# A change to a kernel

A Trainium2 kernel in raw Bass for eight cores. Each change is traced through the code before it is run; then its result is given, and at the end why.

## The inputs

From the reference program:

~~~python
D_MODEL = 2048
BATCH = 4
SEQ = 4096
DEPTH = 1
PLE_DIM = 256
D_FF = 4 * D_MODEL
EPS = 1e-6
GLA_HEADS = 4
GLA_KEY_W = D_MODEL // 4
GLA_VAL_W = D_MODEL // 2
GLA_DK = GLA_KEY_W // GLA_HEADS
GLA_DV = GLA_VAL_W // GLA_HEADS
GATE_RANK = 16
GATE_TAU = 16.0
CHUNK = 64
SB_W = D_MODEL // 2
SB_DH = 128
SB_HEADS = SB_W // SB_DH
SB_BLOCK = 128
IN_SPLITS = (GLA_KEY_W, GLA_KEY_W, GLA_VAL_W, GATE_RANK, GLA_VAL_W,
             SB_W, SB_W, SB_W, D_MODEL, D_MODEL)
IN_W = sum(IN_SPLITS)
kernel_name = "hybrid_gla_stickbreaking_gated_block"
def setup_inputs(seed: int = 0) -> dict:
    key = jax.random.key(seed)
    ks = jax.random.split(key, 20)
    def w(k, shape, fan_in):
        return jax.random.normal(k, shape, jnp.float32) * (fan_in ** -0.5)
    def gain(k, n):
        return 1.0 + 0.02 * jax.random.normal(k, (DEPTH, n), jnp.float32)
    return {
        "x": jax.random.normal(ks[0], (BATCH, SEQ, D_MODEL), jnp.float32),
        "p": jax.random.normal(ks[1], (DEPTH, BATCH, SEQ, PLE_DIM), jnp.float32),
        "norm_mix_pre": gain(ks[2], D_MODEL),
        "norm_mix_post": gain(ks[3], D_MODEL),
        "w_in": w(ks[4], (DEPTH, D_MODEL, IN_W), D_MODEL),
        "w_gate_up": w(ks[5], (DEPTH, GATE_RANK, GLA_KEY_W), GATE_RANK),
        "b_gate": 0.1 * jax.random.normal(ks[6], (DEPTH, GLA_KEY_W), jnp.float32),
        "gla_norm": gain(ks[7], GLA_DV),
        "w_branch_gla": w(ks[8], (DEPTH, GLA_VAL_W, D_MODEL), GLA_VAL_W),
        "w_branch_sb": w(ks[9], (DEPTH, SB_W, D_MODEL), SB_W),
        "w_out": w(ks[10], (DEPTH, D_MODEL, D_MODEL), D_MODEL),
        "norm_mlp_pre": gain(ks[11], D_MODEL),
        "norm_mlp_post": gain(ks[12], D_MODEL),
        "w_mlp_up": w(ks[13], (DEPTH, D_MODEL, D_FF), D_MODEL),
        "w_mlp_down": w(ks[14], (DEPTH, D_FF, D_MODEL), D_FF),
        "norm_ple": gain(ks[15], D_MODEL),
        "w_ple_gate": w(ks[16], (DEPTH, D_MODEL, D_MODEL), D_MODEL),
        "w_ple_proj": w(ks[17], (DEPTH, PLE_DIM, D_MODEL), PLE_DIM),
    }
~~~

## The kernel

This version passes the check below. Parts that the changes do not touch are left out, as marked.

~~~python
import numpy as np
import concourse.bass as bass
import concourse.mybir as mybir
from concourse.bass_utils import run_bass_kernel_spmd
from contextlib import ExitStack
from dataclasses import dataclass
F32 = mybir.dt.float32
BF16 = mybir.dt.bfloat16
AF = mybir.ActivationFunctionType
ALU = mybir.AluOpType
EPS = 1e-6
NSLOT = 5
SCALE = float(128 ** -0.5)
G_PRE, G_POST, G_MPRE, G_MPOST, G_PLE, G_GLA = 0, 16, 32, 48, 64, 80
NA = 24
class Marks:
    def __init__(self, nc, es, table):
        self.nc = nc
        self.es = es
        self.table = table
        self.made = {}
        self.handles = {}
        self.count = {}
    def handle(self, sem):
        if sem not in self.handles:
            self.handles[sem] = self.es.enter_context(self.nc.semaphore(sem))
        return self.handles[sem]
    def tick(self, sem, *events, by=1):
        self.count[sem] = self.count.get(sem, 0) + by
        for ev in events:
            self.made[ev] = (sem, self.count[sem])
        return self.handle(sem), by
    def at(self, *event):
        if self.table is None:
            return None, 0
        return self.table[event]
class Engine:
    def __init__(self, e, marks):
        self.e = e
        self.marks = marks
        self.seen = {}
    def wait_ge(self, sem, val):
        if sem is None or self.seen.get(sem, 0) >= val:
            return
        self.seen[sem] = val
        self.e.wait_ge(self.marks.handle(sem), val)
# ... lines 47 to 70 left out
    def __init__(self):
        self.uses = [0] * 8
        self.turn = [0] * 8
        self.n = 0
        self.held = set()
    def take(self, pool):
        b = min((b for b in pool if b not in self.held), key=lambda b: self.turn[b])
        self.uses[b] += 1
        self.touch(b)
        return b, self.uses[b]
    def touch(self, b):
        self.n += 1
        self.turn[b] = self.n
# ... lines 84 to 88 left out
    out, done, k = [], 0.0, 0
    resting = False
    for it in base:
# ... lines 92 to 113 left out
    for it in base:
# ... lines 115 to 130 left out
class Plan:
    def __init__(self):
        self.panels = []
        self.steps = []
        self.loads = []
        self.items = []
    def dense(self, kind, J, t, c, pans=(), q=0, atoms=4, u=16.0):
        x = Chunk(kind, J, t, c, pans=tuple(pans), q=q, atoms=atoms)
        return [Item("mm", u / atoms, J, t, c, a, x) for a in range(atoms)]
    def prep(self, J, t):
        return [Item("xprep", 0, J, t, f) for f in range(8)] + [Item("rstd_x", 6.0, J, t)]
    def two(self, kind, name, g, J, t, **kw):
        p = (name, g)
        return self.dense(kind, J, t, 2 * (g % 8 if name in ("up", "dn") else g), pans=(p,), **kw) + self.dense(kind, J, t, 2 * (g % 8 if name in ("up", "dn") else g) + 1, pans=(p,), **kw)
    def tm_half(self, kind, name, half, J, t):
        out = []
        for blk in range(4):
            out.extend(self.dense(kind, J, t, 4 * half + blk, pans=((name, 2 * half), (name, 2 * half + 1))))
        return out
    def proj_head(self, J, t):
        own = t == 1
        L = []
# ... lines 153 to 169 left out
    def proj_tail(self, J, t):
        L = []
        for g in range(4):
            L += self.two("sk", "sk", g, J, t)
        for half in range(2):
            L += self.tm_half("sv", "sv", half, J, t)
        if t == 1:
            for g in range(4):
                L += self.two("sq", "sq", g, J, t)
        return L
    def gla(self, J):
        L = []
        for m in range(8):
            if m % 2 == 1:
                ob = {}
                L.append(Item("gla_sc", 1.0, J, 1, m))
                for b2 in range(2):
                    L.append(Item("gla_o", 2.0, J, 1, m, b2, x=ob))
                L.append(Item("gla_ss", 2.0, J, 1, m, x=ob))
            for b2 in range(2):
                L.append(Item("gla_kv", 1.0, J, m % 2, m, b2))
        return L
    def att(self, J):
# ... lines 193 to 205 left out
        L = []
# ... lines 207 to 221 left out
    def norm(self, J, which, att):
        L = [Item("rstd", 4.0, J, which, 0, rest=True)]
        name = "up" if which == 0 else "pg"
        order = (2, 1, 3, 4) if att else (2, 1, 3, 4, 5)
        held = [Chunk(name, J, 1, n, pans=((name, n // 2),)) for n in range(len(order))]
        group = dict(order=order, held=held, sb=5 if att else 6)
        for c in range(16):
            L.append(Item("nchunk", len(held), J, which, c, x=group, rest=True))
            if c % 2 == 0 and c:
                L.append(Item("npair", 4.0, J, which, c // 2 - 1, x=group, rest=True))
        L.append(Item("npair", 4.0, J, which, 7, x=group, rest=True))
        L.append(Item("nrstd", 0, J, which, x=group, rest=True))
        return L, [Item("evac", 0, J, 1, x.c, x=x) for x in held]
    def dense_stage(self, J, att):
        L = []
        for fp in range(8):
# ... lines 238 to 242 left out
        for fp in range(8):
            L += self.two("out", "out", fp, J, 1)
        N, evacs = self.norm(J, 0, att)
        L += N + evacs
        h = len(evacs)
        for q in range(4):
            for fp in range(8):
                L += [i for i in self.two("up", "up", 8 * q + fp, J, 1, q=q) if q or i.c >= h]
            if q == 3:
                L.append(Item("hload", 0, J))
            for fp in range(8):
                L += self.two("dn", "dn", 8 * q + fp, J, 1, q=q)
        L.append(Item("hload2", 0, J))
        N, evacs = self.norm(J, 1, att)
        L += N
        h = len(evacs)
        tail = []
        for c in range(18):
            if c < h:
                tail.append(evacs[c])
            elif c < 16:
                tail += [it for it in self.two("pg", "pg", c // 2, J, 1) if it.c == c]
            if c >= 2:
                tail += self.dense("pp", J, 1, c - 2, atoms=1, u=2.0)
        return L, tail
    def order(self):
        A = [Item("setup")]
        A += self.prep(0, 0)[:8]
        for J in range(4):
            D = []
            if J >= 2:
                D, tail = self.dense_stage(J - 2, True)
                D += spread(tail, self.prep(J, 0), 0.0, 1.0)
            N = self.proj_head(J, 0) + self.proj_tail(J, 0)
            if J == 0:
                N = N[:4] + self.prep(0, 0)[8:] + N[4:]
            D += spread(N, self.prep(J, 1), 0.1, 0.95)
            if J >= 1:
                D = spread(D, pieces, 0.015 if J >= 2 else 0.0, 0.98)
            A += D
            A += self.proj_head(J, 1)
            T = spread(self.proj_tail(J, 1), self.gla(J), 0.0, 0.95)
            if J == 0:
                T = spread(T, self.prep(1, 0), 0.0, 0.95)
            first, pieces = self.att(J)
            A += T + first
            A.append(Item("decs", 0, J))
        D, tail = self.dense_stage(2, True)
        A += spread(D + tail, pieces, 0.015, 0.98)
        D, tail = self.dense_stage(3, False)
        A += D + tail
        self.items = with_middles(A)
    def place(self):
        B = Banks()
# ... lines 297 to 300 left out
        for n, it in enumerate(self.items):
# ... lines 302 to 333 left out
                it.bank = B.take((4 + it.a,))
            if it.op == "qk":
                x["z"] = B.take((3, 4, 5))
            if it.op == "av" and x["first"]:
                x["head"]["po"] = B.take((6 + gh % 2,))
                gh += 1
            if it.op in ("xprep", "hload"):
                it.bank = nx
                nx += 2 if it.op == "hload" else 1
            chunks = []
            if it.op == "mm" and it.a == 0:
                chunks = [x]
            if it.op == "nchunk" and it.c == 0:
# ... lines 347 to 366 left out
def build_once(table):
    nc = bass.Bass("TRN2", target_bir_lowering=False)
    def dram(name, shape, dt=F32, kind="ExternalInput"):
        return nc.dram_tensor(name, shape, dt, kind=kind).ap()
    xs = dram("xs", [8, 128, 8192])
    pp = dram("pp", [4, 128, 1024])
# ... lines 373 to 384 left out
    rbd = dram("rbd", [4, 128, 512], F32, "Internal")
# ... lines 386 to 388 left out
    items = plan.items
    with ExitStack() as es:
        e = es.enter_context
        M = Marks(nc, es, table)
        tick, at = M.tick, M.at
        pe, act, dve, pool, sp = (Engine(x, M) for x in (nc.tensor, nc.scalar, nc.vector, nc.gpsimd, nc.sync))
        def sb(name, shape, dt):
            return e(nc.sbuf_tensor(name, shape, dt))
        ring = [sb("ring%d" % i, [128, 4096], BF16) for i in range(NSLOT)]
        xst = [sb("xst%d" % i, [128, 1024], F32) for i in range(2)]
        rb = [sb("rb%d" % i, [128, 512], F32) for i in range(3)]
        acc = [sb("acc%d" % i, [128, 512], F32) for i in range(2)]
# ... lines 401 to 403 left out
        decs = sb("decs", [128, 9, 4], F32)
        gains = sb("gains_sb", [128, 96], F32)
# ... lines 406 to 420 left out
        def carve(area, off_kb, shape, dt):
            nel = int(np.prod(shape[1:]))
            nbytes = nel * (4 if dt == F32 else 2)
            lo = int(off_kb * 1024)
            assert lo + nbytes <= areas[area] * 1024
            v = raw[area][0:shape[0], lo // 2: (lo + nbytes) // 2]
            if dt == F32:
                v = v.bitcast(F32)
            if len(shape) == 3:
                v = v.rearrange("p (a b) -> p a b", a=shape[1])
            elif len(shape) == 4:
                v = v.rearrange("p (a b c) -> p a b c", a=shape[1], b=shape[2])
            return v
        S2 = ("S0", "S1")
        uO = [carve(s, 0, [128, 16, 512], BF16) for s in S2]
        oaT = [carve(s, 16, [128, 8, 512], BF16) for s in S2]
        qob = [carve(s, 24, [128, 8, 512], BF16) for s in S2]
        fT = [[carve(s, 2 * c, [128, 512], F32) for c in range(16)] for s in S2]
        fP = [[carve(s, 4 * c, [128, 1024], F32) for c in range(8)] for s in S2]
        st_ = [[carve(s, 24 + 2 * i, [128, 512], F32) for i in range(4)] for s in S2]
        xq = [[carve(s, 8 * i, [128, 2048], F32) for i in range(4)] for s in S2]
        uN = [carve("B", 0, [128, 16, 512], BF16), carve("S1", 16, [128, 16, 512], BF16)]
        gv = [carve("B", 16, [128, 4, 1024], BF16), carve("B", 0, [128, 4, 1024], BF16)]
        ktok = [carve("B", 24, [128, 4, 512], BF16), carve("B", 28, [128, 4, 512], BF16)]
        kiT = [carve("B", 28, [128, 4, 512], BF16), carve("B", 8, [128, 4, 512], BF16)]
        qdT = carve("B", 12, [128, 4, 512], BF16)
        sg = [carve("B", 2 * i, [128, 512], F32) for i in range(8)]
# ... lines 448 to 469 left out
        SPS = [carve("W", 6 + i, [128, 512], BF16) for i in range(2)]
        Ab = [carve("W", 8 + i, [128, 512], BF16) for i in range(2)]
        Kt = [carve("W", 10 + 4 * i, [128, 2, 512], BF16) for i in range(2)]
        Vt = [carve("W", 12 + 4 * i, [128, 2, 4, 128], BF16) for i in range(2)]
        ps = [e(nc.psum_tensor("ps%d" % i, [128, 512], F32)) for i in range(8)]
        def U(J, t):
            return uO[J % 2] if t else uN[J == 1]
        def rx(t):
            return rb[0] if t else rb[2]
        def hx(c, n):
            if c < 8:
                return hq[c // 4][:, (c % 4) * 512:(c % 4 + 1) * 512]
            if c < 12:
                k = c - 8
                return xst[(n + k // 2) % 2][:, (k % 2) * 512:(k % 2 + 1) * 512]
            return hq[2][:, (c - 12) * 512:(c - 11) * 512]
        hn = {it.J: it.bank for it in items if it.op == "hload"}
        def tensor_program():
            mm = nc.tensor.matmul
            def chunk_atom(x, a):
                b, k = x.bank
                bk = ps[b]
                if a == 0:
# ... lines 493 to 515 left out
                elif kind in ("brg", "brs"):
                    O = oaT[J % 2] if kind == "brg" else qob[J % 2]
# ... lines 518 to 560 left out
            for it in items:
# ... lines 562 to 655 left out
                elif it.op == "qk":
# ... lines 657 to 662 left out
                    Q = qob[J % 2]
# ... lines 664 to 694 left out
        def scalar_program():
            fn = nc.scalar.activation
            sqn = 0
            def square_acc(ac, first, src, *key, also=()):
                nonlocal sqn
                if first:
                    fn(out=ac[:], in_=src, func=AF.Square).then_inc(*tick("act_first_square", ("sq0",) + key))
                    return
                n = sqn
                sqn += 1
                if n >= 2:
                    act.wait_ge(*at("sqt_added", n - 2))
                fn(out=sqt[:, (n % 2) * 512:(n % 2 + 1) * 512], in_=src, func=AF.Square).then_inc(*tick("act_square", ("sqt", n), *also))
            def rstd(b, k, r, *key):
                act.wait_ge(*at("full", b, k))
                fn(out=r[:], in_=ps[b][:], func=AF.Ln, scale=1.0 / 2048, bias=EPS).then_inc(*tick("act_rstd_ln", ("free", b, k), ("rln",) + key))
                act.wait_ge(*at("rln", *key))
                fn(out=r[:], in_=r[:], func=AF.Exp, scale=-0.5).then_inc(*tick("act_rstd", ("r",) + key))
            def sigmoid_end(t, *key):
                act.wait_ge(*at("den", *key))
                fn(out=t[:], in_=t[:], func=AF.Ln).then_inc(*tick("act_sig_ln", ("sln",) + key))
                act.wait_ge(*at("sln", *key))
                fn(out=t[:], in_=t[:], func=AF.Exp, scale=-1.0).then_inc(*tick("act_sigmoid", ("sig",) + key))
            def chunk_out(x):
# ... lines 719 to 792 left out
                elif kind == "pg":
                    tt = pt[c % 4]
                    act.wait_ge(*at("gate_in", J, c))
                    fn(out=tt[:], in_=tt[:], func=AF.Exp, scale=-1.0).then_inc(*tick("act_sig_exp", ("ex", "pg", J, c)))
            for it in items:
                J, t, c, x = it.J, it.t, it.c, it.x
# ... lines 799 to 801 left out
                    s = 4 * ((c // 2) % 2) + 2 * (x.kind == "gb") + c % 2
                    tt = st_[J % 2][2 * (c % 2) + 1] if x.kind == "go" else pt[c % 4] if x.kind == "pg" else sg[s]
                    sigmoid_end(tt, x.kind, J, c)
                elif it.op == "xprep":
                    act.wait_ge(*at("xst", it.bank))
                    for i in range(2):
                        square_acc(acc[1], c == 0 and i == 0, xst[it.bank % 2][:, i * 512:(i + 1) * 512], J, t, "x", also=[("x_squared", it.bank)] if i else [])
                elif it.op == "rstd":
                    b, k = it.bank
                    act.wait_ge(*at("rb_stored", min(J + 1, 3)))
                    rstd(b, k, rb[0], "m", J, t)
                elif it.op == "rstd_x":
                    b, k = it.bank
                    if t == 0 and J:
                        act.wait_ge(*at("ks", J - 1, 0, 7))
                    if t and J >= 1:
                        act.wait_ge(*at("q", J - 1, 7))
# ... lines 819 to 822 left out
                    if J:
                        for cc in range(8):
                            act.wait_ge(*at("vs", J - 1, t, cc))
                    fn(out=rT[:, t, :], in_=ps[b][:, 0:4], func=AF.Ln, scale=1.0 / 2048, bias=EPS).then_inc(*tick("act_rstd_ln", ("free", b, k), ("rTln", J, t)))
                    act.wait_ge(*at("rTln", J, t))
                    fn(out=rT[:, t, :], in_=rT[:, t, :], func=AF.Exp, scale=-0.5).then_inc(*tick("act_rstd", ("rT", J, t)))
                elif it.op == "nchunk":
                    kind = "up" if t == 0 else "pg"
                    T = mT if t == 0 else fT[J % 2]
# ... lines 832 to 883 left out
        def vector_program():
            V = nc.vector
            sqn = 0
            accn = {0: None, 1: None}
            def square_add(ai, first, *key):
                nonlocal sqn
                if first:
                    accn[ai] = ("sq0",) + key
                    return None
                n = sqn
                sqn += 1
                dve.wait_ge(*at("sqt", n))
                dve.wait_ge(*at(*accn[ai]))
                ev = ("sqt_added", n)
                accn[ai] = ev
                return V.tensor_tensor(out=acc[ai][:], in0=acc[ai][:], in1=sqt[:, (n % 2) * 512:(n % 2 + 1) * 512], op=ALU.add), ev
            def sigmoid_mid(t, *key):
                dve.wait_ge(*at("ex", *key))
                V.tensor_scalar(out=t[:], in0=t[:], scalar1=1e18, scalar2=1.0, op0=ALU.min, op1=ALU.add).then_inc(*tick("dve_sig_den", ("den",) + key))
            def chunk_out(x):
# ... lines 904 to 925 left out
                    V.tensor_tensor(out=st_[J % 2][2 * (c % 2)][:], in0=bk[:], in1=rx(1)[:], op=ALU.mult).then_inc(*tick("dve_scaled", ("scaled", "go", J, c), ("free", b, k)))
# ... lines 927 to 932 left out
                elif kind == "gk":
# ... lines 934 to 937 left out
                    dve.wait_ge(*at("enb_r", J, t, c))
                    V.tensor_tensor(out=kiT[t][:, c, :], in0=bk[:], in1=enb[c % 2][:], op=ALU.mult).then_inc(*tick("dve_ki", ("ki", J, t, c), ("free", b, k)))
                elif kind == "gq":
                    dve.wait_ge(*at("full", b, k))
                    dve.wait_ge(*at("eb_r", J, c))
                    V.scalar_tensor_tensor(out=qdT[:, c, :], in0=bk[:], scalar=SCALE, in1=eb[c % 2][:], op0=ALU.mult, op1=ALU.mult).then_inc(*tick("dve_qd", ("qd", J, c), ("free", b, k)))
                elif kind == "ktr":
                    dve.wait_ge(*at("full", b, k))
                    V.tensor_copy(out=ktok[t][:, c, :], in_=bk[:].bitcast(BF16)[:, 0:512]).then_inc(*tick("dve_kt", ("kt", J, t, c), ("free", b, k)))
                elif kind == "sk":
                    dve.wait_ge(*at("full", b, k))
                    V.tensor_tensor(out=kst[:, c, :], in0=bk[:], in1=rx(t)[:], op=ALU.mult).then_inc(*tick("dve_k", ("free", b, k), ("ks", J, t, c)))
                elif kind == "sv" and not x.alt:
                    dve.wait_ge(*at("full", b, k))
                    V.tensor_scalar(out=vst[:, (c // 4) * 4:(c // 4) * 4 + 4, c % 4, :], in0=bk[:].rearrange("p (h d) -> p h d", h=4), scalar1=rT[:, t, c % 4:c % 4 + 1], scalar2=None, op0=ALU.mult).then_inc(*tick("dve_v", ("free", b, k), ("vs", J, t, c)))
                elif kind == "sq":
                    dve.wait_ge(*at("full", b, k))
                    V.scalar_tensor_tensor(out=qob[J % 2][:, c, :], in0=bk[:], scalar=SCALE, in1=rx(1)[:], op0=ALU.mult, op1=ALU.mult).then_inc(*tick("dve_q", ("free", b, k), ("q", J, c)))
                elif kind in ("ga", "gb"):
                    fp, i = c // 2, c % 2
                    dve.wait_ge(*at("full", b, k))
                    dve.wait_ge(*at("gate_rms", J))
                    if c >= 4:
                        dve.wait_ge(*at("y", J, c - 4))
                    V.tensor_tensor(out=sg[4 * (fp % 2) + 2 * (kind == "gb") + i][:], in0=bk[:], in1=rb[1][:], op=ALU.mult).then_inc(*tick("dve_scaled", ("scaled", kind, J, c), ("free", b, k)))
                elif kind in ("brg", "brs"):
                    fp, i = c // 2, c % 2
                    gate = "ga" if kind == "brg" else "gb"
                    tt = sg[4 * (fp % 2) + 2 * (kind == "brs") + i]
                    dve.wait_ge(*at("full", b, k))
                    dve.wait_ge(*at("sig", gate, J, c))
                    V.tensor_tensor(out=tt[:], in0=bk[:], in1=tt[:], op=ALU.mult).then_inc(*tick("dve_gated", ("gated", gate, J, c), ("free", b, k)))
                elif kind == "out":
                    dve.wait_ge(*at("full", b, k))
# ... lines 972 to 975 left out
                elif kind == "up":
# ... lines 977 to 981 left out
                    else:
                        dve.wait_ge(*at("h1_stored", J, 12 + n))
                    V.scalar_tensor_tensor(out=rt[n % 4][:], in0=bk[:], scalar=0.0, in1=rb[1][:], op0=ALU.max, op1=ALU.mult).then_inc(*tick("dve_relu", ("relu", J, n), ("free", b, k)))
                elif kind == "dn":
                    F = fT[J % 2][c]
# ... lines 987 to 1011 left out
            for it in items:
                J, t, c, x = it.J, it.t, it.c, it.x
                if it.op == "setup":
# ... lines 1015 to 1019 left out
                    V.memset(Tst[:], 0.0)
                    V.memset(decs[:], 1.0).then_inc(*tick("dve_setup", ("onesf",)))
                elif it.op == "mm" and it.a == x.atoms - 1 or it.op == "evac":
                    chunk_out(x)
# ... lines 1024 to 1027 left out
                elif it.op == "end":
                    if J and c == 0:
                        dve.wait_ge(*at("ob", J - 1, 7))
                    dve.wait_ge(*at("sig", "go", J, c))
                    V.tensor_tensor(out=silu_g[:, c, :], in0=st_[J % 2][2 * (c % 2)][:], in1=st_[J % 2][2 * (c % 2) + 1][:], op=ALU.mult).then_inc(*tick("dve_silu", ("silu", J, c)))
                elif it.op == "xprep":
                    dve.wait_ge(*at("xst", it.bank))
                    dve.wait_ge(*at("gains"))
                    for i in range(2):
                        cc = 2 * c + i
                        if t and J >= 2:
                            dve.wait_ge(*at("y_stored", J - 2, cc // 2))
                        V.tensor_scalar(out=U(J, t)[:, cc, :], in0=xst[it.bank % 2][:, i * 512:(i + 1) * 512], scalar1=gains[:, G_PRE + cc:G_PRE + cc + 1], scalar2=None,
                                        op0=ALU.mult).then_inc(*tick("dve_u", ("u", J, t, cc)))
                    for i in range(2):
                        got = square_add(1, c == 0 and i == 0, J, t, "x")
                        if got:
                            got[0].then_inc(*tick("dve_square_added", got[1], *([("sumsq_x", J, t)] if c == 7 and i else [])))
                elif it.op == "nchunk":
                    T = mT[c] if t == 0 else fT[J % 2][c]
# ... lines 1048 to 1054 left out
                    dve.wait_ge(*at("r", "m", J, t))
                    V.scalar_tensor_tensor(out=T[:], in0=T[:], scalar=gains[:, gi + c:gi + c + 1], in1=rb[0][:], op0=ALU.mult, op1=ALU.mult).then_inc(*tick("dve_normed", ("hn", J, t, c)))
                    dve.wait_ge(*at("hn", J, t, c))
                    done = [("h", J, t, c)]
                    if t and c in (9, 11):
                        done.append(("xst_free", hn[J] + (c - 9) // 2))
                    V.tensor_tensor(out=T[:], in0=T[:], in1=add, op=ALU.add).then_inc(*tick("dve_residual", *done))
                elif it.op == "npair":
                    dve.wait_ge(*at("psq", J, t, c))
# ... lines 1064 to 1126 left out
        def gpsimd_program():
            G = nc.gpsimd
            issued = 0
            def panel_load():
                nonlocal issued
                p = issued
                issued += 1
                if p >= NSLOT:
                    pool.wait_ge(*at("panel_done", p - NSLOT))
                name, i = plan.panels[p]
                G.dma_start(out=ring[p % NSLOT][:], in_=wd[name][i]).then_inc(*tick("ring%d_loaded" % (p % NSLOT), ("panel", p), by=16))
            for it in items:
                J, t, c, x = it.J, it.t, it.c, it.x
                if it.op == "setup":
                    G.dma_start(out=wglr[:], in_=w_glr).then_inc(*tick("wglr_loaded", ("wglr",), by=16))
                    while issued < NSLOT:
                        panel_load()
                    for buf, lo, ev in ((idb, 0, "idb"), (negM, 128, "negM"), (negUb, 256, "negU"), (maskC, 512, "maskC")):
                        G.dma_start(out=buf[:], in_=consts_d[:, lo:lo + 128]).then_inc(*tick(ev + "_loaded", (ev,), by=16))
                elif it.op == "mm" and it.a == x.atoms - 1 or it.op == "evac":
                    if x.kind == "brs":
                        fp, i = x.c // 2, x.c % 2
                        s = 4 * (fp % 2) + i
                        pool.wait_ge(*at("gated", "ga", J, x.c))
                        pool.wait_ge(*at("gated", "gb", J, x.c))
                        if x.c == 0:
                            for h in range(8):
                                pool.wait_ge(*at("k_stored", last_proj(J)[0], last_proj(J)[1], h))
                            for half in range(2):
                                pool.wait_ge(*at("v_stored", last_proj(J)[0], last_proj(J)[1], half))
                        G.tensor_tensor(out=yT[:, x.c, :], in0=sg[s][:], in1=sg[s + 2][:], op=ALU.add).then_inc(*tick("pool_y", ("y", J, x.c)))
                    if x.kind == "pp":
                        pool.wait_ge(*at("embedded", J, x.c))
                        pool.wait_ge(*at("h", J, 1, x.c))
                        G.tensor_tensor(out=fT[J % 2][x.c][:], in0=fT[J % 2][x.c][:], in1=pt[x.c % 4][:], op=ALU.add).then_inc(*tick("pool_y_added", ("y_added", J, x.c)))
                    for _ in x.ends:
                        if issued < len(plan.panels):
                            panel_load()
                elif it.op == "hload2":
                    if J:
                        pool.wait_ge(*at("embedded", J - 1, 15))
                    G.dma_start(out=pT[:], in_=pp[J]).then_inc(*tick("pT_loaded", ("pT", J), by=16))
                elif it.op == "nchunk" and t == 1 and c == 3:
                    pool.wait_ge(*at("h", J, 1, 3))
                    G.dma_start(out=wpp[:], in_=w_pp).then_inc(*tick("wpp_loaded", ("wpp", J), by=16))
                elif it.op == "uu" and x["first"]:
                    if x["h"] < 2:
                        pool.wait_ge(*at("gla_end", J))
                    if x["h"] >= 2:
                        pool.wait_ge(*at("head_end", J, x["h"] - 2))
                    G.memset(SPS[x["h"] % 2][:], 0.0).then_inc(*tick("pool_suffix_zero", ("SPS_zero", J, x["h"])))
        def last_proj(J):
            return (min(J + 1, 3), 1)
        xsrc = {}
        xtile = {it.bank: (it.J, it.t, 2 * it.c + 1) for it in items if it.op == "xprep"}
        for it in items:
            if it.op == "xprep":
                xsrc[it.bank] = (xs[2 * it.J + it.t, :, it.c * 1024:(it.c + 1) * 1024], None)
            elif it.op == "hload":
                for k in range(2):
                    xsrc[it.bank + k] = (h1d[:, (4 + k) * 1024:(5 + k) * 1024], (it.J, 8 + 2 * k))
        def sync_program():
            S = nc.sync
            issued = 0
            def xst_load():
                nonlocal issued
                n = issued
                issued += 1
                src, h1 = xsrc[n]
                if n >= 2 and xsrc[n - 2][1] is None:
                    sp.wait_ge(*at("x_squared", n - 2))
                    sp.wait_ge(*at("u", *xtile[n - 2]))
                elif n >= 2:
                    sp.wait_ge(*at("xst_free", n - 2))
                done = [("xst", n)]
                if h1:
                    for i in range(2):
                        sp.wait_ge(*at("h1_stored", h1[0], h1[1] + i))
                        done.append(("hx", h1[0], h1[1] + i))
                S.dma_start(out=xst[n % 2][:], in_=src).then_inc(*tick("xst%d_loaded" % (n % 2), *done, by=16))
            def gate_rms_load(J):
                sp.wait_ge(*at("rb_stored", J))
                if J:
                    sp.wait_ge(*at("gate_in", J - 1, 15))
                S.dma_start(out=rb[1][:], in_=rbd[J]).then_inc(*tick("gate_rms_loaded", ("gate_rms", J), by=16))
            for it in items:
                J, t, c, x = it.J, it.t, it.c, it.x
                if it.op == "setup":
                    xst_load()
                    xst_load()
                    for buf, src, ev in ((gains, gains_d, "gains"), (triN, consts_d[:, 384:512], "triN"), (wg1sb, wg1, "wg1")):
                        S.dma_start(out=buf[:], in_=src).then_inc(*tick(ev + "_loaded", (ev,), by=16))
                elif it.op == "rstd_x" and t == 1:
                    sp.wait_ge(*at("r", "x", J, 1))
                    S.dma_start(out=rbd[J], in_=rb[0][:]).then_inc(*tick("rb_stored", ("rb_stored", J), by=16))
                elif it.op == "decs":
                    if J >= 1:
                        gate_rms_load(J - 1)
                elif it.op == "xprep":
                    if issued < len(xsrc) and xsrc[issued][1] is None:
                        xst_load()
                elif it.op == "mm" and it.a == x.atoms - 1 or it.op == "evac":
                    k = x.kind
                    if k == "sk":
                        sp.wait_ge(*at("ks", J, t, x.c))
                        S.dma_start(out=kcache[J, x.c, :, t, :], in_=kst[:, x.c, :]).then_inc(*tick("kst%d_stored" % x.c, ("k_stored", J, t, x.c), by=16))
                    if k == "sv" and x.c % 4 == 3:
                        half = x.c // 4
                        for blk in range(4):
                            sp.wait_ge(*at("vs", J, t, 4 * half + blk))
                        S.dma_start(out=vcache[J, 4 * half:4 * half + 4, :, t, :, :].rearrange("h p b d -> p h (b d)"),
                                    in_=vst[:, 4 * half:4 * half + 4, :, :].rearrange("p h b d -> p h (b d)")).then_inc(*tick("vst%d_stored" % half, ("v_stored", J, t, half), by=16))
                    if k == "pp":
                        sp.wait_ge(*at("y_added", J, x.c))
                        S.dma_start(out=y[J, :, x.c * 512:(x.c + 1) * 512], in_=fT[J % 2][x.c][:]).then_inc(*tick("y%d_stored" % x.c, ("y_stored", J, x.c), by=16))
                    if k == "pg" and x.c == 15 and J == 2:
                        gate_rms_load(3)
                elif it.op == "kvload":
                    lJ, h, Jk = plan.loads[c]
                    if h == 0 and Jk == lJ:
                        sp.wait_ge(*at("gla_end", J))
                    if c >= 2:
                        sp.wait_ge(*at("KV_used", c - 2))
                    for tt in range(2):
                        sp.wait_ge(*at("k_stored", Jk, tt, h))
                        sp.wait_ge(*at("v_stored", Jk, tt, h // 4))
                    S.dma_start(out=Kt[c % 2], in_=kcache[Jk, h]).then_inc(*tick("K%d_loaded" % (c % 2), ("K", c), by=16))
                    S.dma_start(out=Vt[c % 2], in_=vcache[Jk, h]).then_inc(*tick("V%d_loaded" % (c % 2), ("V", c), by=16))
                elif it.op == "xqload":
                    for cc in range(14, 16):
                        sp.wait_ge(*at("gated", "gb", J, cc))
                    for i in range(4):
                        S.dma_start(out=xq[J % 2][i][:], in_=xs[2 * J + 1, :, i * 2048:(i + 1) * 2048]).then_inc(*tick("xq%d_loaded" % i, ("xq", J, i), by=16))
                elif it.op == "nchunk" and t == 1 and c in (9, 11):
                    if issued < len(xsrc) and xsrc[issued][1] is None:
                        xst_load()
                elif it.op == "nchunk" and t == 0:
                    sp.wait_ge(*at("h", J, 0, c))
                    S.dma_start(out=h1d[:, c * 512:(c + 1) * 512], in_=mT[c][:]).then_inc(*tick("h1_%d_stored" % c, ("h1_stored", J, c), by=16))
                elif it.op == "hload":
                    sp.wait_ge(*at("a", J, 3, 15))
                    for i in range(2):
                        for cc in range(4 * i, 4 * i + 4):
                            sp.wait_ge(*at("h1_stored", J, cc))
                        S.dma_start(out=hq[i][:], in_=h1d[:, i * 2048:(i + 1) * 2048]).then_inc(*tick("hq%d_loaded" % i, *[("hx", J, cc) for cc in range(4 * i, 4 * i + 4)], by=16))
                    xst_load()
                    xst_load()
                elif it.op == "hload2":
                    sp.wait_ge(*at("dn_read", J, 3))
                    for cc in range(12, 16):
                        sp.wait_ge(*at("h1_stored", J, cc))
                    S.dma_start(out=hq[2][:], in_=h1d[:, 6144:8192]).then_inc(*tick("hq2_loaded", *[("hx", J, cc) for cc in range(12, 16)], by=16))
            for c in range(16):
                sp.wait_ge(*at("y_stored", 3, c))
        tensor_program()
        scalar_program()
# ... lines 1283 to 1286 left out
def build():
    made = build_once(None)[1]
    return build_once(made)[0]
def _fm(W):
    K, N = W.shape
    return np.ascontiguousarray(W.reshape(K // 128, 128, N // 256, 256).transpose(2, 1, 0, 3).reshape(N // 256, 128, (K // 128) * 256))
def _tm(W):
    K, N = W.shape
    return np.ascontiguousarray(W.reshape(2, 8, 128, N // 512, 512).transpose(3, 0, 2, 1, 4).reshape(2 * (N // 512), 128, 4096))
# ... lines 1296 to 1315 left out
    gains = np.zeros((128, 96), np.float32)
# ... lines 1317 to 1329 left out
def _tokens(xb, c):
    blocks = xb.reshape(32, 128, -1)
    if c == 0:
        blocks = np.concatenate([np.zeros_like(blocks[:1]), blocks[:31]], 0)
    return blocks.reshape(4, 4, 2, 128, -1)
def _featmajor(t):
    return t.T.reshape(-1, 128, 512).transpose(1, 0, 2).reshape(128, -1)
def prep_core(inp, b, c):
    x = np.asarray(inp["x"], dtype=np.float32)
    p = np.asarray(inp["p"], dtype=np.float32)
    xb = _tokens(x[b], c)
    pb = _tokens(p[0, b], c)
    xs = np.stack([_featmajor(xb[j, :, t].reshape(512, 2048)) for j in range(4) for t in range(2)], 0)
    pp = np.stack([_featmajor(pb[j, :, 1].reshape(512, 256)) for j in range(4)], 0)
    return {"xs": np.ascontiguousarray(xs), "pp": np.ascontiguousarray(pp)}
_CACHE = {}
# ... lines 1346 to 1365 left out
~~~

## The check

Each version is built for the chip and then run in the instruction-level simulator with its race detector on. The run must end, and the outputs must be finite and agree with the reference within bounds. A version can fail by a data race, a semaphore race, a deadlock, NaN or inf, wrong values, a read of memory that it has not written, or a refusal by the build. The simulator fills memory that was never written with NaN and refuses most reads of bytes that still belong to an earlier tile.

## Change 1, to the kernel above

~~~diff
--- before.py
+++ after.py
@@ -248,22 +248,28 @@
         for q in range(4):
             for fp in range(8):
                 L += [i for i in self.two("up", "up", 8 * q + fp, J, 1, q=q) if q or i.c >= h]
-            if q == 3:
-                L.append(Item("hload", 0, J))
+                if q == 3 and fp == 3:
+                    L.append(Item("hload", 0, J))
             for fp in range(8):
+                if q == 3 and 1 <= fp <= 3:
+                    L.append(Item("hload", 0, J, a=fp))
                 L += self.two("dn", "dn", 8 * q + fp, J, 1, q=q)
         L.append(Item("hload2", 0, J))
         N, evacs = self.norm(J, 1, att)
         L += N
         h = len(evacs)
         tail = []
-        for c in range(18):
+        done = 0
+        for c in range(19):
             if c < h:
                 tail.append(evacs[c])
             elif c < 16:
                 tail += [it for it in self.two("pg", "pg", c // 2, J, 1) if it.c == c]
-            if c >= 2:
-                tail += self.dense("pp", J, 1, c - 2, atoms=1, u=2.0)
+            while c >= h and done < min(c - 2, 2 * (c - h) + 2, 16):
+                tail += self.dense("pp", J, 1, done, atoms=1, u=2.0)
+                done += 1
+        for c in range(done, 16):
+            tail += self.dense("pp", J, 1, c, atoms=1, u=2.0)
         return L, tail
     def order(self):
         A = [Item("setup")]
@@ -337,7 +343,7 @@
             if it.op == "av" and x["first"]:
                 x["head"]["po"] = B.take((6 + gh % 2,))
                 gh += 1
-            if it.op in ("xprep", "hload"):
+            if it.op == "xprep" or it.op == "hload" and it.a == 0:
                 it.bank = nx
                 nx += 2 if it.op == "hload" else 1
             chunks = []
@@ -438,6 +444,7 @@
         fT = [[carve(s, 2 * c, [128, 512], F32) for c in range(16)] for s in S2]
         fP = [[carve(s, 4 * c, [128, 1024], F32) for c in range(8)] for s in S2]
         st_ = [[carve(s, 24 + 2 * i, [128, 512], F32) for i in range(4)] for s in S2]
+        x0 = [carve("S1", 4 * i, [128, 1024], F32) for i in range(8)]
         xq = [[carve(s, 8 * i, [128, 2048], F32) for i in range(4)] for s in S2]
         uN = [carve("B", 0, [128, 16, 512], BF16), carve("S1", 16, [128, 16, 512], BF16)]
         gv = [carve("B", 16, [128, 4, 1024], BF16), carve("B", 0, [128, 4, 1024], BF16)]
@@ -476,6 +483,10 @@
             return uO[J % 2] if t else uN[J == 1]
         def rx(t):
             return rb[0] if t else rb[2]
+        def rg(J):
+            return rb[2] if J == 3 else rb[1]
+        def xin(n):
+            return x0[n] if n < 8 else xst[n % 2]
         def hx(c, n):
             if c < 8:
                 return hq[c // 4][:, (c % 4) * 512:(c % 4 + 1) * 512]
@@ -483,7 +494,7 @@
                 k = c - 8
                 return xst[(n + k // 2) % 2][:, (k % 2) * 512:(k % 2 + 1) * 512]
             return hq[2][:, (c - 12) * 512:(c - 11) * 512]
-        hn = {it.J: it.bank for it in items if it.op == "hload"}
+        hn = {it.J: it.bank for it in items if it.op == "hload" and it.a == 0}
         def tensor_program():
             mm = nc.tensor.matmul
             def chunk_atom(x, a):
@@ -805,7 +816,7 @@
                 elif it.op == "xprep":
                     act.wait_ge(*at("xst", it.bank))
                     for i in range(2):
-                        square_acc(acc[1], c == 0 and i == 0, xst[it.bank % 2][:, i * 512:(i + 1) * 512], J, t, "x", also=[("x_squared", it.bank)] if i else [])
+                        square_acc(acc[1], c == 0 and i == 0, xin(it.bank)[:, i * 512:(i + 1) * 512], J, t, "x", also=[("x_squared", it.bank)] if i else [])
                 elif it.op == "rstd":
                     b, k = it.bank
                     act.wait_ge(*at("rb_stored", min(J + 1, 3)))
@@ -959,7 +970,7 @@
                     dve.wait_ge(*at("gate_rms", J))
                     if c >= 4:
                         dve.wait_ge(*at("y", J, c - 4))
-                    V.tensor_tensor(out=sg[4 * (fp % 2) + 2 * (kind == "gb") + i][:], in0=bk[:], in1=rb[1][:], op=ALU.mult).then_inc(*tick("dve_scaled", ("scaled", kind, J, c), ("free", b, k)))
+                    V.tensor_tensor(out=sg[4 * (fp % 2) + 2 * (kind == "gb") + i][:], in0=bk[:], in1=rg(J)[:], op=ALU.mult).then_inc(*tick("dve_scaled", ("scaled", kind, J, c), ("free", b, k)))
                 elif kind in ("brg", "brs"):
                     fp, i = c // 2, c % 2
                     gate = "ga" if kind == "brg" else "gb"
@@ -1037,7 +1048,7 @@
                         cc = 2 * c + i
                         if t and J >= 2:
                             dve.wait_ge(*at("y_stored", J - 2, cc // 2))
-                        V.tensor_scalar(out=U(J, t)[:, cc, :], in0=xst[it.bank % 2][:, i * 512:(i + 1) * 512], scalar1=gains[:, G_PRE + cc:G_PRE + cc + 1], scalar2=None,
+                        V.tensor_scalar(out=U(J, t)[:, cc, :], in0=xin(it.bank)[:, i * 512:(i + 1) * 512], scalar1=gains[:, G_PRE + cc:G_PRE + cc + 1], scalar2=None,
                                         op0=ALU.mult).then_inc(*tick("dve_u", ("u", J, t, cc)))
                     for i in range(2):
                         got = square_add(1, c == 0 and i == 0, J, t, "x")
@@ -1139,6 +1150,7 @@
                 J, t, c, x = it.J, it.t, it.c, it.x
                 if it.op == "setup":
                     G.dma_start(out=wglr[:], in_=w_glr).then_inc(*tick("wglr_loaded", ("wglr",), by=16))
+                    pool.wait_ge(*at("xst", 4))
                     while issued < NSLOT:
                         panel_load()
                     for buf, lo, ev in ((idb, 0, "idb"), (negM, 128, "negM"), (negUb, 256, "negU"), (maskC, 512, "maskC")):
@@ -1182,7 +1194,7 @@
         for it in items:
             if it.op == "xprep":
                 xsrc[it.bank] = (xs[2 * it.J + it.t, :, it.c * 1024:(it.c + 1) * 1024], None)
-            elif it.op == "hload":
+            elif it.op == "hload" and it.a == 0:
                 for k in range(2):
                     xsrc[it.bank + k] = (h1d[:, (4 + k) * 1024:(5 + k) * 1024], (it.J, 8 + 2 * k))
         def sync_program():
@@ -1193,36 +1205,38 @@
                 n = issued
                 issued += 1
                 src, h1 = xsrc[n]
-                if n >= 2 and xsrc[n - 2][1] is None:
+                if n >= 10 and xsrc[n - 2][1] is None:
                     sp.wait_ge(*at("x_squared", n - 2))
                     sp.wait_ge(*at("u", *xtile[n - 2]))
-                elif n >= 2:
+                elif n >= 10:
                     sp.wait_ge(*at("xst_free", n - 2))
                 done = [("xst", n)]
                 if h1:
                     for i in range(2):
                         sp.wait_ge(*at("h1_stored", h1[0], h1[1] + i))
                         done.append(("hx", h1[0], h1[1] + i))
-                S.dma_start(out=xst[n % 2][:], in_=src).then_inc(*tick("xst%d_loaded" % (n % 2), *done, by=16))
+                S.dma_start(out=xin(n)[:], in_=src).then_inc(*tick("x0_%d_loaded" % n if n < 8 else "xst%d_loaded" % (n % 2), *done, by=16))
             def gate_rms_load(J):
                 sp.wait_ge(*at("rb_stored", J))
-                if J:
+                if 0 < J < 3:
                     sp.wait_ge(*at("gate_in", J - 1, 15))
-                S.dma_start(out=rb[1][:], in_=rbd[J]).then_inc(*tick("gate_rms_loaded", ("gate_rms", J), by=16))
+                if J == 3:
+                    for cc in range(8):
+                        sp.wait_ge(*at("ks", 3, 0, cc))
+                S.dma_start(out=rg(J)[:], in_=rbd[J]).then_inc(*tick("gate_rms_loaded", ("gate_rms", J), by=16))
             for it in items:
                 J, t, c, x = it.J, it.t, it.c, it.x
                 if it.op == "setup":
-                    xst_load()
-                    xst_load()
+                    for n in range(8):
+                        xst_load()
                     for buf, src, ev in ((gains, gains_d, "gains"), (triN, consts_d[:, 384:512], "triN"), (wg1sb, wg1, "wg1")):
                         S.dma_start(out=buf[:], in_=src).then_inc(*tick(ev + "_loaded", (ev,), by=16))
                 elif it.op == "rstd_x" and t == 1:
                     sp.wait_ge(*at("r", "x", J, 1))
                     S.dma_start(out=rbd[J], in_=rb[0][:]).then_inc(*tick("rb_stored", ("rb_stored", J), by=16))
-                elif it.op == "decs":
-                    if J >= 1:
+                    if J:
                         gate_rms_load(J - 1)
-                elif it.op == "xprep":
+                elif it.op == "xprep" and (J or t or c >= 6):
                     if issued < len(xsrc) and xsrc[issued][1] is None:
                         xst_load()
                 elif it.op == "mm" and it.a == x.atoms - 1 or it.op == "evac":
@@ -1239,7 +1253,7 @@
                     if k == "pp":
                         sp.wait_ge(*at("y_added", J, x.c))
                         S.dma_start(out=y[J, :, x.c * 512:(x.c + 1) * 512], in_=fT[J % 2][x.c][:]).then_inc(*tick("y%d_stored" % x.c, ("y_stored", J, x.c), by=16))
-                    if k == "pg" and x.c == 15 and J == 2:
+                    if k == "sv" and x.c == 7 and J == 3 and t:
                         gate_rms_load(3)
                 elif it.op == "kvload":
                     lJ, h, Jk = plan.loads[c]
@@ -1264,13 +1278,17 @@
                     sp.wait_ge(*at("h", J, 0, c))
                     S.dma_start(out=h1d[:, c * 512:(c + 1) * 512], in_=mT[c][:]).then_inc(*tick("h1_%d_stored" % c, ("h1_stored", J, c), by=16))
                 elif it.op == "hload":
-                    sp.wait_ge(*at("a", J, 3, 15))
-                    for i in range(2):
+                    i = it.a
+                    if i >= 2:
+                        xst_load()
+                    else:
+                        if i == 0:
+                            sp.wait_ge(*at("dn_read", J, 2))
+                        else:
+                            sp.wait_ge(*at("a", J, 3, 15))
                         for cc in range(4 * i, 4 * i + 4):
                             sp.wait_ge(*at("h1_stored", J, cc))
                         S.dma_start(out=hq[i][:], in_=h1d[:, i * 2048:(i + 1) * 2048]).then_inc(*tick("hq%d_loaded" % i, *[("hx", J, cc) for cc in range(4 * i, 4 * i + 4)], by=16))
-                    xst_load()
-                    xst_load()
                 elif it.op == "hload2":
                     sp.wait_ge(*at("dn_read", J, 3))
                     for cc in range(12, 16):
~~~

### Trace

**1. The hunks, in order.**
- `dense_stage`: `hload` becomes four items. `a=0` follows `up` q=3, fp=3, and a=1..3 precede `dn` fp=1..3.
- `dense_stage`: the tail loop runs to 19, and the `pp` chunks are released by a new `done` count. This touches the `pt` slots.
- `place`, `hn`, `xsrc`: only `hload` with `a == 0` takes banks and sources.
- `x0`: eight [128, 1024] F32 views of area S1, 0 to 32 KiB. `xin(n)` picks `x0[n]` for n<8, else `xst[n % 2]`.
- `rg(J)`: `rb[2]` for J=3, else `rb[1]`. The `ga`/`gb` operand follows it.
- `xprep` on ACT and DVE reads `xin`.
- Pool setup waits `xst` 4 before the panels.
- SP: `xst_load` uses new semaphores `x0_n_loaded`, and its waits start at n=10.
- SP: `gate_rms_load(J-1)` moves to `rstd_x`, and load 3 moves to the last `sv` of J=3.
- SP: `hload` is split by `a`.

**2. Input loads.** Setup issues n=0..7 into eight views, each with its own semaphore. `xprep` with c=6 and c=7 issues n=8 and n=9 into the first uses of `xst[0]` and `xst[1]`. The next xprep, n=8 (J=0, t=1, c=0), issues n=10, which waits `x_squared` 8 and `u` of tile 8. That closes the slot reuse. Index 8 is bank 8 because prep(0,0) holds exactly eight xpreps. Each x0 view is 4 KiB, and the eight end at 32 KiB, as `fT` does in the same area.

**3. Does anything overwrite x0 early?** `uN[1]` lies at S1 16 to 32 KiB, over x0[4..7], and is written by xprep (1,0) on DVE. DVE has by then added the squares of (0,0), and `dve.wait_ge(*at("sqt", n))` orders those ACT reads before it. DVE's own reads of x0 are ordered in the same chain by `u` and `sumsq_x`, which precede the projection and later loads. Views of S1 among the omitted lines cannot be judged. No fault shows here.

**4. Pool setup.** `pool.wait_ge(*at("xst", 4))` depends on SP's fifth load. That load has no wait and nothing on Pool before it. No cycle.

**5. The hload split.** `a=0` waits `dn_read(J, 2)`, from the previous q, which is earlier in item order. `a=1` waits `a(J,3,15)`, whose up chunk precedes the dn loop. `a=2` and `a=3` each issue one xst load, consecutive in `issued`, and the `hn` bank still matches. Where `hq` lies is omitted. No visible cycle.

**6. The tail loop, run by hand.** With att true, `order=(2, 1, 3, 4)` gives h=4.
- Old loop: c=2 appends evac 2 then pp 0, c=3 appends evac 3 then pp 1, and c=4 appends pg 4. So pp 0 stands before pg 4.
- New loop: c=0..3 append only evacs 0..3, because `c >= h` is false. At c=4 the `elif` appends all four atoms of pg 4 first. Then `min(2, 2, 16)` = 2 lets out pp 0 and pp 1. The order is evac 0..3, pg 4, pp 0, pp 1.
- c=5: pg 5, then min(3, 4)=3 gives pp 2. c=6: pg 6, then pp 3. At the end, c=18 gives min(16, ...) so all sixteen are emitted.
- Stage 3 has h=5: evac 4 also precedes pp 0, and pg 5 precedes pp 0 and pp 1.

**7. Can pg 4 run before pp 0?** The gate tile of chunk c is `pt[c % 4]`: ACT has `tt = pt[c % 4]` after `gate_in`, and Pool adds `in1=pt[x.c % 4][:]`. Chunks 0 and 4 therefore share `pt[0]`, and the diff does not enlarge or reindex it.

The Pool add for chunk 0 waits `embedded(J, 0)` and then signals `y_added(J, 0)`. That add is handled at item pp 0. The chunk-0 gate has to stay in `pt[0]` until then.

The producer of `gate_in(J, 4)` must refill `pt[0]`. ACT waits for that event, and Pool cannot read PSUM, so the producer is DVE. The DVE branch for `pg` is left out, so the spelling of its wait is not visible. The passing kernel reused `pt[0]` between Pool's read and this write, across engines, so some wait must make the refill follow Pool's chunk-0 add.

**8. Following that wait.** DVE at pg 4 stops until the chunk-0 add on Pool is done. Pool stops at `pool.wait_ge(*at("embedded", J, 0))`. That event belongs to the pp 0 chunk output, which consumes a PSUM bank and the gate tile and comes later in DVE's own stream than pg 4. The Trainium skill's PSUM page calls the VectorE queue strict FIFO, so DVE cannot go on to pp 0. DVE waits for Pool and Pool waits for DVE.

Does `spread` rescue it? It mixes prep or attention items into the tail. Its body is partly omitted, but its callers need the tail's own order kept. If no such wait existed, `pt[0]` would lose gate 0 instead; the old kernel would then have been unguarded, so the cycle is the reading that fits. It arises in the tail of stage 0, at J=2.

**9. The gate loads, after the finding.** Load J-1 at `rstd_x(J,1)` for J=2 and 3 waits `gate_in(J-2, 15)`, earlier in the item list. That protects `rb[1]`.

Load 3 writes `rb[2]`, whose visible DVE readers at t=0 are covered by the eight `ks(3, 0, cc)` waits. It no longer waits `gate_in(2, 15)`, however.

Load 2 is issued at `rstd_x(3,1)` and load 3 at sv 7 of J=3. Both count on `gate_rms_loaded`, to 48 and 64. The visible wait for 48 is in stage 2, after the J loop. No printed line makes SP wait for load 2 before issuing load 3. The skill's DMA page says that two in-flight DMAs sharing one semaphore can fill each other's count. If nothing else orders the two loads, the wait for 48 could be met by a mixture, which would be a semaphore race. It lies later in the run than the tail of stage 0.

**10. Weighing.** One fault and one possible one stand. The tail reorder should stall DVE and Pool on `pt[0]` on every schedule, at the first dense tail. The shared `gate_rms_loaded` count may be a semaphore race, reached only in J=3, after that stall. The forecast is a deadlock, with the semaphore race as the second possibility.

Verdict before the run: it deadlocks (chance of passing: 4 in 100).

### Result

The version deadlocked.

~~~text
DeadlockException: Deadlock detected!
simulate(): machine quiescent with 5 timeline(s) still parked — deadlock:
  Core 0: DVE waits for PL, PL waits for DVE.
  Core 0: DVE is stuck at I-38543 (EventSemaphore, just before kernel.py:1017): pool_y_added (Sem232) is 0 and must be >= 1. PL I-44909 (TensorTensor, kernel.py:1173) would add 1, but comes 1 instruction after I-44908, where PL is stuck; 63 more instructions would add to it.
  Core 0: PL is stuck at I-44908 (EventSemaphore, just before kernel.py:1173): dve_embedded (Sem166) is 0 and must be >= 1. DVE I-38553 (TensorTensor, kernel.py:1022) would add 1, but comes 10 instructions after I-38543, where DVE is stuck; 63 more instructions would add to it.
  Core 0: PE is stuck at I-8363 (EventSemaphore, just before kernel.py:543): dve_gate_in (Sem163) is 4 and must be >= 5. DVE I-38544 (TensorTensor, kernel.py:1017) would add 1, but comes 1 instruction after I-38543, where DVE is stuck; 59 more instructions would add to it.
  Core 0: ACT is stuck at I-29592 (EventSemaphore, just before kernel.py:807): dve_gate_in (Sem163) is 4 and must be >= 5. DVE I-38544 (TensorTensor, kernel.py:1017) would add 1, but comes 1 instruction after I-38543, where DVE is stuck; 59 more instructions would add to it.
  Core 0: SP is stuck at I-46395 (EventSemaphore, just before kernel.py:1218): act_square (Sem169) is 90 and must be >= 91. ACT I-29597 (Activation, kernel.py:718) would add 1, but comes 5 instructions after I-29592, where ACT is stuck; 149 more instructions would add to it.
~~~

## Trying a fix

Steps 6 to 8 found this: DVE I-38543 wants pool_y_added at 1, while PL I-44908 wants dve_embedded at 1, ten DVE instructions later. The repair here puts each pp c-4 before chunk c. Step 9's uncounted load 3 is ordered behind load 2.

~~~diff
--- before.py
+++ after.py
@@ -266,5 +266,5 @@
             elif c < 16:
                 tail += [it for it in self.two("pg", "pg", c // 2, J, 1) if it.c == c]
-            while c >= h and done < min(c - 2, 2 * (c - h) + 2, 16):
+            while done < min(c - 2, 16):
                 tail += self.dense("pp", J, 1, done, atoms=1, u=2.0)
                 done += 1
@@ -1224,4 +1224,5 @@
                     for cc in range(8):
                         sp.wait_ge(*at("ks", 3, 0, cc))
+                    sp.wait_ge(*at("gate_rms", 2))
                 S.dma_start(out=rg(J)[:], in_=rbd[J]).then_inc(*tick("gate_rms_loaded", ("gate_rms", J), by=16))
             for it in items:
~~~

Now pp 0 follows evac 3, and every later pp c-3 follows chunk c, so each pt slot is released before chunk c needs it, with four or five held chunks. The wait for gate_rms 2 names a load that SP issued earlier, so it adds no cycle. The remaining risk is in code the stall hid: the split hload in the later stages, whose hq places are left out, and unseen readers of rb[2]. Chance of passing: 77 in 100.

The patched version passed the check.

The pass bears out the new tail order: the slot cycle is cured. It was not run on a chip. It gives up part of the change, the hold on `pp` until `c >= h` and the cap that lets `pp` catch up from two at `c == h`. The added wait for `gate_rms` 2 was not tested alone. It puts load 3's increments after the ones that the wait for 48 counts, which is an order that makes that wait safe. A semaphore of its own for load 3 in `gate_rms_load` is another place.

## Why change 1 failed

The rule, from code and message: in each in-order stream, a slot's refill must stand after the producer step that the slot's release needs. The skill's PSUM page calls the VectorE queue strict FIFO, so a chip would hang too. Before the change, each `pp` c-2 was appended right after chunk c, which left one chunk, c+1, between the last use of a gate tile and its refill at chunk c+2.

The trace in hindsight. The forecast was right. Steps 6 to 8 decided it, by the message's very cycle. Steps 7 and 8 rested on a left-out DVE wait, and step 8 on the partly omitted `spread`; the message confirms the wait and the cycle.

The second point, of steps 9 and 10, was a doubt from the printed lines: they show no wait of SP for load 2 before load 3. No run reported such a race.

To carry over. When a change reorders work that shares a few rotating buffers, list each in-order engine's new sequence and check that the step leading to a slot's release comes before that slot's refill, at the first chunk that reuses a slot, held (evac 4 for `h` = 5) or not (`pg` 4 for `h` = 4), and for every value of `h`.
